# A change to a kernel

A Trainium2 kernel in Tile. Each change is traced through the code before it is run; then its result is given, and at the end why.

## The inputs

From the reference program:

~~~python
D_MODEL = 1024
BATCH = 1
SEQ = 1024
DEPTH = 1
HGRN_EXPAND = 128
HGRN_WIDTH = D_MODEL
HGRN_HEADS = HGRN_WIDTH // HGRN_EXPAND
HGRN_HEAD_V = HGRN_WIDTH // HGRN_HEADS
HGRN_CHUNK = 16
POOL_WINDOWS = (2, 4, 8, 16)
POOL_GROUPS = len(POOL_WINDOWS)
POOL_WIDTH = D_MODEL
POOL_GROUP_DIM = POOL_WIDTH // POOL_GROUPS
D_FF = 4 * D_MODEL
IN_COLS = 4 * HGRN_WIDTH + POOL_WIDTH + 2 * D_MODEL
DEEPNORM_ALPHA = (2.0 * DEPTH) ** 0.25
DEEPNORM_BETA = (8.0 * DEPTH) ** -0.25
LN_EPS = 1e-5
RMS_EPS = 1e-6
kernel_name = "hgrn2_multiscale_pool_gated_hybrid_deepnorm"
_drawn_inputs = setup_inputs
def setup_inputs(seed: int = 0) -> dict:
    key = jax.random.key(seed)
    ks = jax.random.split(key, 15)
    f32 = jnp.float32
    nrm = lambda k, s: jax.random.normal(k, s, f32)
    return {
        "x": nrm(ks[0], (BATCH, SEQ, D_MODEL)),
        "w_in": nrm(ks[1], (DEPTH, D_MODEL, IN_COLS)) * D_MODEL ** -0.5,
        "lb_logits": nrm(ks[2], (DEPTH + 1, HGRN_WIDTH)) * 0.5,
        "hgrn_norm_g": 1.0 + 0.05 * nrm(ks[3], (DEPTH, HGRN_WIDTH)),
        "w_a": nrm(ks[4], (DEPTH, HGRN_WIDTH, D_MODEL)) * HGRN_WIDTH ** -0.5,
        "w_pool": nrm(ks[5], (DEPTH, POOL_GROUPS, POOL_GROUP_DIM, POOL_GROUP_DIM)) * POOL_GROUP_DIM ** -0.5,
        "pool_scale": 1.0 + 0.05 * nrm(ks[6], (DEPTH, POOL_WIDTH)),
        "w_out": nrm(ks[7], (DEPTH, D_MODEL, D_MODEL)) * (D_MODEL ** -0.5) * DEEPNORM_BETA,
        "ln1_g": 1.0 + 0.05 * nrm(ks[8], (DEPTH, D_MODEL)),
        "ln1_b": 0.02 * nrm(ks[9], (DEPTH, D_MODEL)),
        "w_up": nrm(ks[10], (DEPTH, D_MODEL, D_FF)) * D_MODEL ** -0.5,
        "w_down": nrm(ks[11], (DEPTH, D_FF, D_MODEL)) * (D_FF ** -0.5) * DEEPNORM_BETA,
        "ln2_g": 1.0 + 0.05 * nrm(ks[12], (DEPTH, D_MODEL)),
        "ln2_b": 0.02 * nrm(ks[13], (DEPTH, D_MODEL)),
    }
def setup_inputs(seed=0):
    import zlib
    import numpy as np
    out = dict(_drawn_inputs(seed))
    spreads = {}
    factors = {'lb_logits': 6.24, 'hgrn_norm_g': 8.0, 'pool_scale': 4.593, 'ln1_b': 2.727, 'ln2_b': 2.755}
    for name, (base, spread) in spreads.items():
        noise = np.random.default_rng([zlib.crc32(name.encode()), seed]).standard_normal(out[name].shape)
        drawn = base * np.exp(spread * noise) if base else spread * noise
        out[name] = __import__('jax').numpy.asarray(drawn.astype(out[name].dtype))
    for name, factor in factors.items():
        out[name] = (out[name] * factor).astype(out[name].dtype)
    return out
~~~

## The kernel

This version passes the check below.

~~~python
import math
from contextlib import ExitStack
import concourse.bass as bass
import concourse.tile as tile
from concourse import mybir
from concourse.masks import make_identity
from concourse._compat import with_exitstack
F32 = mybir.dt.float32
F32R = mybir.dt.float32r
U32 = mybir.dt.uint32
AF = mybir.ActivationFunctionType
ALU = mybir.AluOpType
P = 128
S = 1024
D = 1024
FF = 4096
KT = D // P
HEADS = 8
HALF = 512
CH = HALF // P
SUB = 16
NB = HALF // SUB
HALO = 16
WINDOWS = (2, 4, 8, 16)
ALPHA = 2.0 ** 0.25
LN_EPS = 1e-5
RMS_EPS = 1e-6
QSCALE = float(P) ** -0.5
PSUM = bass.MemoryType.PSUM
@with_exitstack
def tile_hybrid_block(
    ctx: ExitStack,
    tc: tile.TileContext,
    x: bass.AP,
    w_in: bass.AP,
    lb_logits: bass.AP,
    hgrn_norm_g: bass.AP,
    w_a: bass.AP,
    w_pool: bass.AP,
    pool_scale: bass.AP,
    w_out: bass.AP,
    ln1_g: bass.AP,
    ln1_b: bass.AP,
    w_up: bass.AP,
    w_down: bass.AP,
    ln2_g: bass.AP,
    ln2_b: bass.AP,
    out: bass.AP,
):
    nc = tc.nc
    V, A, G, PE = nc.vector, nc.scalar, nc.gpsimd, nc.tensor
    x2, out2 = x[0], out[0]
    w_in, w_a, w_out, w_up, w_down, w_pool = (
        t[0] for t in (w_in, w_a, w_out, w_up, w_down, w_pool)
    )
    const = ctx.enter_context(tc.tile_pool(name="const", bufs=1))
    act = ctx.enter_context(tc.tile_pool(name="act", bufs=44))
    wp = ctx.enter_context(tc.tile_pool(name="wp", bufs=3))
    rows = ctx.enter_context(tc.tile_pool(name="rows", bufs=8))
    pp = ctx.enter_context(tc.tile_pool(name="pp", bufs=4, space=PSUM))
    seq = [0]
    def nm(s):
        seq[0] += 1
        return f"{s}_{seq[0]}"
    def act_tile():
        return act.tile([P, HALF], F32R, tag="act", name=nm("act"))
    def ps_tile(tag="pj", bufs=4):
        return pp.tile([P, HALF], F32, tag=tag, name=nm("ps_" + tag), bufs=bufs)
    def f(t):
        return t.bitcast(F32)
    def load_weight(src, shape, pool=None, tag="", bufs=3):
        n = shape[0] * shape[1]
        pool = pool or wp
        with tc.high_priority():
            raw = wp.tile([P, 1024], F32, tag="raw", name=nm("raw"), bufs=2)
            hi = pool.tile([P, 1024], F32R, tag=tag + "wh", name=nm("wh"), bufs=bufs)
            lo = pool.tile([P, 1024], F32R, tag=tag + "wl", name=nm("wl"), bufs=bufs)
            nc.sync.dma_start(out=raw[:, :n].rearrange("p (a b) -> p a b", b=shape[1]), in_=src)
            A.copy(hi[:, :n], raw[:, :n])
            V.tensor_sub(lo[:, :n], raw[:, :n], f(hi[:, :n]))
        return tuple(t[:, :n].rearrange("p (a b) -> p a b", b=shape[1]) for t in (hi, lo))
    def load_cols(src, c0, kt=KT, ncols=P):
        return load_weight(src[:, c0 : c0 + ncols].rearrange("(k p) c -> p k c", p=P), (kt, ncols))
    def load_rows(src, r0, **kw):
        return load_weight(src[r0 : r0 + P, :].rearrange("p (k c) -> p k c", c=HALF), (2, HALF), **kw)
    def mm3(ps, terms):
        n = len(terms)
        for i, (wh, wl, xh, xl) in enumerate(terms):
            PE.matmul(ps, wh, xh, start=i == 0, stop=False)
            PE.matmul(ps, wh, xl, start=False, stop=False)
            PE.matmul(ps, wl, xh, start=False, stop=i == n - 1)
    def split_act(src):
        hi, lo = act_tile(), act_tile()
        A.copy(hi, src)
        V.tensor_sub(lo, src, f(hi))
        return hi, lo
    ident = const.tile([P, P], F32, name="ident")
    make_identity(nc, ident)
    cmask = const.tile([P, P], F32, name="cmask")
    G.memset(cmask, 1.0)
    G.affine_select(
        out=cmask, in_=cmask, compare_op=ALU.is_ge, fill=0.0, base=0,
        pattern=[[1, P]], channel_multiplier=-1,
    )
    starts = const.tile([P, NB, SUB], F32, name="starts")
    G.memset(starts, 0.0)
    G.memset(starts[:, :, 0:1], 1.0)
    eps_rms = const.tile([P, 1], F32, name="eps_rms")
    G.memset(eps_rms, RMS_EPS)
    eps_ln = const.tile([P, 1], F32, name="eps_ln")
    G.memset(eps_ln, LN_EPS)
    inv_n = const.tile([P, HALO], F32, name="inv_n")
    for i in range(HALO):
        G.memset(inv_n[:, i : i + 1], 1.0 / (i + 1))
    att = [const.tile([P, CH, P], F32, name=f"att{i}") for i in range(2)]
    for t in att:
        G.memset(t, 0.0)
    xh = [[None] * KT for _ in range(2)]
    xl = [[None] * KT for _ in range(2)]
    def split_x(u, rt, th, tl):
        for k in range(KT):
            ps = ps_tile("tr", 2)
            for c in range(CH):
                PE.transpose(ps[:, c * P : (c + 1) * P], rt[c][:, k * P : (k + 1) * P], ident)
            th[u][k], tl[u][k] = split_act(ps)
    for u in range(2):
        rt = []
        for c in range(CH):
            xr = rows.tile([P, D], F32, tag="rows", name=nm("xr"))
            t = u * CH + c
            nc.sync.dma_start(out=xr, in_=x2[t * P : (t + 1) * P, :])
            rt.append(xr)
        split_x(u, rt, xh, xl)
    prm_r = const.tile([32, P], F32, name="prm_r")
    nc.sync.dma_start(out=prm_r[0:16, :], in_=lb_logits.rearrange("l (j p) -> (l j) p", p=P))
    nc.sync.dma_start(out=prm_r[16:24, :], in_=hgrn_norm_g[0].rearrange("(j p) -> j p", p=P))
    nc.sync.dma_start(out=prm_r[24:32, :], in_=pool_scale[0].rearrange("(j p) -> j p", p=P))
    prm = const.tile([P, 32], F32, name="prm")
    ps = ps_tile("tr", 2)
    PE.transpose(ps[:, 0:32], prm_r, ident[0:32, 0:32])
    V.tensor_copy(prm, ps[:, 0:32])
    g_col, pscale = prm[:, 16:24], prm[:, 24:32]
    lb = const.tile([P, 8], F32, name="lb")
    one_lb = const.tile([P, 8], F32, name="one_lb")
    e01 = const.tile([P, 16], F32, name="e01")
    V.tensor_max(lb, prm[:, 0:8], prm[:, 8:16])
    V.tensor_sub(e01[:, 0:8], prm[:, 0:8], lb)
    V.tensor_sub(e01[:, 8:16], prm[:, 8:16], lb)
    A.activation(e01, e01, AF.Exp)
    V.tensor_add(lb, e01[:, 0:8], e01[:, 8:16])
    V.reciprocal(lb, lb)
    V.tensor_mul(lb, lb, e01[:, 0:8])
    V.tensor_scalar(one_lb, lb, -1.0, 1.0, ALU.mult, ALU.add)
    with tc.tile_pool(name="tmp", bufs=1) as tmp:
        def tt(tag, bufs=1):
            return tmp.tile([P, HALF], F32, tag=tag, name=nm(tag), bufs=bufs)
        def tw(tag, bufs=1):
            return tmp.tile([P, HALO + HALF], F32, tag=tag, name=nm(tag), bufs=bufs)
        def small(tag, shape, bufs=2):
            return tmp.tile(shape, F32, tag=tag, name=nm(tag), bufs=bufs)
        def project(c0, evac):
            wh, wl = load_cols(w_in, c0)
            for u in range(2):
                ps = ps_tile()
                mm3(ps, [(wh[:, k], wl[:, k], xh[u][k], xl[u][k]) for k in range(KT)])
                with tc.high_priority():
                    evac(u, ps)
        def head_inputs(h):
            fs, qs, vs, og = [], [], [], []
            def ev_f(u, ps):
                t = tw("sig", 4)[:, :HALF]
                A.activation(t, ps, AF.Sigmoid)
                V.tensor_scalar(t, t, one_lb[:, h : h + 1], lb[:, h : h + 1], ALU.mult, ALU.add)
                fs.append(t)
            def ev_q(u, ps):
                t = tt("q", 3)
                A.activation(t, ps, AF.Sigmoid)
                V.scalar_tensor_tensor(t, ps, QSCALE, t, ALU.mult, ALU.mult)
                qs.append(t)
            def ev_v(u, ps):
                t = tt("tG")
                A.copy(t, ps)
                pt = ps_tile("tr", 2)
                for c in range(CH):
                    PE.transpose(pt[:, c * P : (c + 1) * P], t[:, c * P : (c + 1) * P], ident)
                t = tt("v", 3)
                A.copy(t, pt)
                vs.append(t)
            def ev_og(u, ps):
                t = tt("og", 3)
                A.activation(t, ps, AF.Sigmoid)
                og.append(t)
            project(1 * D + h * P, ev_f)
            project(0 * D + h * P, ev_q)
            project(2 * D + h * P, ev_v)
            project(3 * D + h * P, ev_og)
            return fs, qs, vs, og
        def blk(t):
            return t.rearrange("p (b s) -> p b s", s=SUB)
        def pair(t):
            return t.rearrange("p (b e s) -> p b e s", e=2, s=SUB)
        def half64(t, e):
            return t.rearrange("p (c e b s) -> p c e b s", e=2, b=2, s=2 * SUB)[:, :, e]
        def bc(a, shape):
            return a.unsqueeze(len(a.shape)).to_broadcast(shape)
        def hgrn(h, u, ft, q, v, og, state):
            fd = tt("tA")
            V.tensor_tensor_scan(fd, starts.rearrange("p b s -> p (b s)"), ft, 1.0, ALU.max, ALU.mult)
            V.tensor_scalar(ft, ft, -1.0, 1.0, ALU.mult, ALU.add)
            k = ft
            r = tt("tC")
            V.reciprocal(r, fd)
            T = small("T", [P, NB])
            G.tensor_copy(T, blk(fd)[:, :, SUB - 1])
            T2 = T.rearrange("p (b e) -> p b e", e=2)
            p32 = small("p32", [P, CH, 4])
            p32f = p32.rearrange("p c b -> p (c b)")
            G.tensor_mul(p32f, T2[:, :, 0], T2[:, :, 1])
            p64 = small("p64", [P, CH, 2])
            p32p = p32f.rearrange("p (b e) -> p b e", e=2)
            G.tensor_mul(p64.rearrange("p c e -> p (c e)"), p32p[:, :, 0], p32p[:, :, 1])
            dec = small("dec", [P, CH])
            G.tensor_mul(dec, p64[:, :, 0], p64[:, :, 1])
            eq = small("eq", [P, CH, 4])
            G.memset(eq[:, :, 0:1], 1.0)
            G.tensor_copy(eq[:, :, 1], p32[:, :, 0])
            G.tensor_copy(eq[:, :, 2], p64[:, :, 0])
            G.tensor_mul(eq[:, :, 3], p64[:, :, 0], p32[:, :, 2])
            ek = small("ek", [P, CH, 4])
            G.memset(ek[:, :, 3:4], 1.0)
            G.tensor_copy(ek[:, :, 2], p32[:, :, 3])
            G.tensor_copy(ek[:, :, 1], p64[:, :, 1])
            G.tensor_mul(ek[:, :, 0], p64[:, :, 1], p32[:, :, 1])
            V.tensor_mul(q, q, fd)
            kc = tt("tD")
            V.tensor_mul(kc, k, r)
            kr = tt("tE")
            V.tensor_mul(blk(kr), blk(kc), bc(T, [P, NB, SUB]))
            V.tensor_copy(pair(kc)[:, :, 0], pair(kr)[:, :, 0])
            qc = tt("tF")
            V.tensor_copy(pair(qc)[:, :, 1], pair(q)[:, :, 1])
            V.tensor_mul(
                pair(qc)[:, :, 0], pair(q)[:, :, 0],
                bc(pair(r)[:, :, 0, SUB - 1], [P, NB // 2, SUB]),
            )
            V.tensor_mul(pair(q)[:, :, 1], pair(q)[:, :, 1], bc(T2[:, :, 0], [P, NB // 2, SUB]))
            V.tensor_mul(pair(kr)[:, :, 0], pair(kr)[:, :, 0], bc(T2[:, :, 1], [P, NB // 2, SUB]))
            q64 = tmp.tile([P, CH, 2, 32], F32, tag="q64", name=nm("q64"))
            k64 = tmp.tile([P, CH, 2, 32], F32, tag="k64", name=nm("k64"))
            V.tensor_copy(q64[:, :, 0], half64(q, 1)[:, :, 0])
            V.tensor_mul(q64[:, :, 1], half64(q, 1)[:, :, 1], bc(p32[:, :, 2], [P, CH, 32]))
            V.tensor_copy(k64[:, :, 1], half64(kr, 0)[:, :, 1])
            V.tensor_mul(k64[:, :, 0], half64(kr, 0)[:, :, 0], bc(p32[:, :, 1], [P, CH, 32]))
            qi = tt("tA")
            b32 = lambda t: t.rearrange("p (b s) -> p b s", s=32)
            V.tensor_mul(b32(qi), b32(q), bc(eq.rearrange("p c b -> p (c b)"), [P, 16, 32]))
            ke = tt("tC")
            V.tensor_mul(b32(ke), b32(kr), bc(ek.rearrange("p c b -> p (c b)"), [P, 16, 32]))
            pt = ps_tile("tr", 2)
            for c in range(CH):
                PE.transpose(pt[:, c * P : (c + 1) * P], ke[:, c * P : (c + 1) * P], ident)
            ket = tt("tH")
            A.copy(ket, pt)
            ds = ps_tile("hg", 2)
            for c in range(CH):
                PE.matmul(ds[:, c * P : (c + 1) * P], ket[:, c * P : (c + 1) * P], v[:, c * P : (c + 1) * P], start=True, stop=True)
            st = tt("st", 2)
            for c in range(CH):
                o = st[:, c * P : (c + 1) * P]
                if state is None and c == 0:
                    V.tensor_copy(o, ds[:, 0:P])
                else:
                    prev = state[:, 3 * P :] if c == 0 else st[:, (c - 1) * P : c * P]
                    V.scalar_tensor_tensor(o, prev, dec[:, c : c + 1], ds[:, c * P : (c + 1) * P], ALU.mult, ALU.add)
            sc = ps_tile("hg", 2)
            for c in range(CH):
                w = slice(c * P, (c + 1) * P)
                PE.matmul(sc[:, w], kc[:, w], qc[:, w], start=True, stop=True)
            for c in range(CH):
                PE.matmul(
                    sc[0:64, c * P + 64 : (c + 1) * P],
                    k64[:, c].rearrange("p a b -> p (a b)"),
                    q64[:, c].rearrange("p a b -> p (a b)"),
                    start=True, stop=True,
                )
            for c in range(CH):
                for b in (0, 2):
                    lo = c * P + b * 32
                    PE.matmul(
                        sc[b * 32 : b * 32 + 32, lo + 32 : lo + 64],
                        kr[:, lo : lo + 32], q[:, lo + 32 : lo + 64], start=True, stop=True,
                    )
            at = att[(2 * h + u) % 2]
            V.copy_predicated(
                at, cmask.bitcast(U32).unsqueeze(1).to_broadcast([P, CH, P]),
                sc.rearrange("p (c t) -> p c t", t=P),
            )
            o = ps_tile("hg", 2)
            for c in range(CH):
                w = slice(c * P, (c + 1) * P)
                first = state is None and c == 0
                PE.matmul(o[:, w], at[:, c], v[:, w], start=True, stop=first)
                if not first:
                    prev = state[:, 3 * P :] if c == 0 else st[:, (c - 1) * P : c * P]
                    PE.matmul(o[:, w], qi[:, w], prev, start=False, stop=True)
            ss = small("ss", [P, CH])
            on = tt("tG")
            for c in range(CH):
                w = slice(c * P, (c + 1) * P)
                A.activation(on[:, w], o[:, w], AF.Square, accum_out=ss[:, c : c + 1])
            A.activation(ss, ss, AF.Sqrt, bias=eps_rms, scale=1.0 / P)
            V.reciprocal(ss, ss)
            for c in range(CH):
                w = slice(c * P, (c + 1) * P)
                A.activation(on[:, w], o[:, w], AF.Copy, scale=ss[:, c : c + 1])
            pt = ps_tile("tr", 2)
            for c in range(CH):
                PE.transpose(pt[:, c * P : (c + 1) * P], on[:, c * P : (c + 1) * P], ident)
            V.scalar_tensor_tensor(og, pt, g_col[:, h : h + 1], og, ALU.mult, ALU.mult)
            return st, split_act(og)
        m = [None] * 8
        def apply_w_a(hp, parts):
            ws = [load_rows(w_a, (hp + i) * P) for i in range(2)]
            for j in range(8):
                if m[j] is None:
                    m[j] = rows.tile([P, S], F32, tag="rows", name=nm("m"))
                for u in range(2):
                    ps = ps_tile()
                    mm3(ps, [
                        (*(w[:, j // CH, j % CH * P : (j % CH + 1) * P] for w in ws[i]), *parts[hp + i][u])
                        for i in range(2)
                    ])
                    mu = m[j][:, u * HALF : (u + 1) * HALF]
                    if hp == 0:
                        A.copy(mu, ps)
                    else:
                        V.tensor_add(mu, mu, ps)
        nxt = head_inputs(0)
        parts = {}
        for h in range(HEADS):
            fs, qs, vs, og = nxt
            state, parts[h] = None, []
            for u in range(2):
                state, hl = hgrn(h, u, fs[u], qs[u], vs[u], og[u], state)
                parts[h].append(hl)
            if h + 1 < HEADS:
                nxt = head_inputs(h + 1)
            if h >= 2 and h % 2 == 0:
                apply_w_a(h - 2, parts)
        def pool_inputs(g):
            pv = [[None, None], [None, None]]
            for i in range(2):
                def ev_pv(u, ps):
                    t = tw("sig", 4)
                    if u == 0:
                        G.memset(t[:, 0:HALO], 0.0)
                    else:
                        G.tensor_copy(t[:, 0:HALO], pv[i][0][:, HALF:])
                    A.copy(t[:, HALO:], ps)
                    pv[i][u] = t
                project(4 * D + (2 * g + i) * P, ev_pv)
            return pv
        pv = pool_inputs(0)
        apply_w_a(6, parts)
        merged = [[None] * KT for _ in range(2)]
        for g, win in enumerate(WINDOWS):
            if g:
                pv = pool_inputs(g)
            pl = [[None, None], [None, None]]
            for u in range(2):
                for i in range(2):
                    cur = pv[i][u]
                    for lev in range(g + 1):
                        s = 1 << lev
                        nx = tw("tA" if lev % 2 == 0 else "tC")
                        lo = 2 * s - 1
                        V.tensor_add(nx[:, lo:], cur[:, lo:], cur[:, lo - s : HALO + HALF - s])
                        cur = nx
                    pd = tt("tD")
                    V.scalar_tensor_tensor(pd, cur[:, HALO:], 1.0 / win, pv[i][u][:, HALO:], ALU.mult, ALU.subtract)
                    if u == 0:
                        V.tensor_mul(pd[:, : win - 1], cur[:, HALO : HALO + win - 1], inv_n[:, : win - 1])
                        V.tensor_sub(pd[:, : win - 1], pd[:, : win - 1], pv[i][u][:, HALO : HALO + win - 1])
                    hi = tmp.tile([P, HALF], F32R, tag="q", name=nm("plh"), bufs=3)
                    lo = tmp.tile([P, HALF], F32R, tag="v", name=nm("pll"), bufs=3)
                    A.copy(hi, pd)
                    V.tensor_sub(lo, pd, f(hi))
                    pl[u][i] = (hi, lo)
            wph, wpl = load_cols(w_pool[g], 0, kt=2, ncols=256)
            for i in range(2):
                j = 2 * g + i
                gb = [None, None]
                def ev_gb(u, ps):
                    gb[u] = tt("og", 3)
                    A.activation(gb[u], ps, AF.Sigmoid)
                def ev_ga(u, ps):
                    t = tt("tE")
                    A.activation(t, ps, AF.Sigmoid)
                    mu = m[j][:, u * HALF : (u + 1) * HALF]
                    V.tensor_mul(mu, mu, t)
                project(6 * D + j * P, ev_gb)
                project(5 * D + j * P, ev_ga)
                for u in range(2):
                    ps = ps_tile()
                    mm3(ps, [
                        (wph[:, c, i * P : (i + 1) * P], wpl[:, c, i * P : (i + 1) * P], *pl[u][c])
                        for c in range(2)
                    ])
                    V.scalar_tensor_tensor(gb[u], ps, pscale[:, j : j + 1], gb[u], ALU.mult, ALU.mult)
                    mu = m[j][:, u * HALF : (u + 1) * HALF]
                    V.tensor_add(mu, mu, gb[u])
                    merged[u][j] = split_act(mu)
    with tc.tile_pool(name="mlp", bufs=1) as mp:
        lng = {}
        for name, src in (("g1", ln1_g), ("b1", ln1_b), ("g2", ln2_g), ("b2", ln2_b)):
            lng[name] = mp.tile([P, D], F32, tag="ln_" + name[0], name="ln_" + name)
            nc.scalar.dma_start(out=lng[name], in_=src.to_broadcast([P, D]))
        def stats(t, cc, st):
            V.bn_stats(st[:, cc], t[:, cc * HALF : (cc + 1) * HALF])
        def layer_norm(t, st, gk, bk):
            mv = mp.tile([P, 4], F32, tag="lmv", name=nm("lmv"), bufs=4)
            V.bn_aggr(mv[:, 0:2], st)
            A.activation(mv[:, 2:3], mv[:, 1:2], AF.Sqrt, bias=eps_ln)
            V.reciprocal(mv[:, 2:3], mv[:, 2:3])
            V.tensor_scalar(mv[:, 3:4], mv[:, 0:1], mv[:, 2:3], -1.0, ALU.mult, ALU.mult)
            A.activation(t, t, AF.Identity, bias=mv[:, 3:4], scale=mv[:, 2:3])
            V.tensor_mul(t, t, lng[gk])
            G.tensor_add(t, t, lng[bk])
        def stat_tile():
            return mp.tile([P, 2, 6], F32, tag="lst", name=nm("lst"), bufs=8)
        moving = dict(pool=mp, tag="m", bufs=4)
        r = [None] * 8
        st1 = [None] * 8
        x1h = [[None] * KT for _ in range(2)]
        x1l = [[None] * KT for _ in range(2)]
        for cc in range(2):
            wo = []
            for k2 in range(0, KT, 2):
                hi, lo = load_weight(
                    w_out[k2 * P : (k2 + 2) * P, cc * HALF : (cc + 1) * HALF].rearrange("(k p) c -> p k c", p=P),
                    (2, HALF), **({} if cc == 0 and k2 < 6 else moving),
                )
                for k in range(2):
                    wo.append((hi[:, k], lo[:, k]))
            for t in range(8):
                u, c = divmod(t, CH)
                if cc == 0:
                    r[t] = rows.tile([P, D], F32, tag="rows", name=nm("r"))
                    st1[t] = stat_tile()
                    nc.sync.dma_start(out=r[t], in_=x2[t * P : (t + 1) * P, :])
                ps = ps_tile()
                w = slice(c * P, (c + 1) * P)
                mm3(ps, [(merged[u][k][0][:, w], merged[u][k][1][:, w], *wo[k]) for k in range(KT)])
                rc = r[t][:, cc * HALF : (cc + 1) * HALF]
                V.scalar_tensor_tensor(rc, rc, ALPHA, ps, ALU.mult, ALU.add)
                stats(r[t], cc, st1[t])
                if cc == 1:
                    layer_norm(r[t], st1[t], "g1", "b1")
                    if c == CH - 1:
                        split_x(u, r[u * CH : t + 1], x1h, x1l)
        def up(ws, u):
            hs = []
            for wh, wl in ws:
                ps = ps_tile()
                mm3(ps, [(wh[:, k], wl[:, k], x1h[u][k], x1l[u][k]) for k in range(KT)])
                with tc.high_priority():
                    rl = mp.tile([P, HALF], F32, tag="rl", name=nm("rl"), bufs=3)
                    A.activation(rl, ps, AF.Relu)
                    V.tensor_mul(rl, rl, rl)
                    hs.append(split_act(rl))
            return hs
        def down(hs, wd, u, first, last):
            for c in range(CH):
                t = u * CH + c
                w = slice(c * P, (c + 1) * P)
                st = stat_tile() if last else None
                for cc in range(2):
                    ps = ps_tile("hg" if cc else "pj", 2 if cc else 4)
                    mm3(ps, [
                        (hh[:, w], hl[:, w], wh[:, cc], wl[:, cc])
                        for (hh, hl), (wh, wl) in zip(hs, wd)
                    ])
                    y = r[t][:, cc * HALF : (cc + 1) * HALF]
                    if first:
                        V.scalar_tensor_tensor(y, y, ALPHA, ps, ALU.mult, ALU.add)
                    else:
                        V.tensor_add(y, y, ps)
                    if last:
                        stats(r[t], cc, st)
                if last:
                    layer_norm(r[t], st, "g2", "b2")
                    nc.sync.dma_start(out=out2[t * P : (t + 1) * P, :], in_=r[t])
        NF = 2
        blocks = [range(i, i + NF) for i in range(0, FF // P, NF)]
        for fb in blocks[:-2]:
            ws = [load_cols(w_up, i * P) for i in fb]
            hs = [up(ws, u) for u in range(2)]
            wd = [load_rows(w_down, i * P, **moving) for i in fb]
            for u in range(2):
                down(hs[u], wd, u, fb[0] == 0, False)
        ws = [load_cols(w_up, i * P) for i in blocks[-2]]
        hs = [up(ws, u) for u in range(2)]
        ws = [load_cols(w_up, i * P) for i in blocks[-1]]
        wd = [
            load_rows(w_down, i * P, **moving)
            for b in blocks[-2:] for i in b
        ]
        for u in range(2):
            hs[u] += up(ws, u)
            down(hs[u], wd, u, False, True)
_INS = [
    "x", "w_in", "lb_logits", "hgrn_norm_g", "w_a", "w_pool", "pool_scale", "w_out",
    "ln1_g", "ln1_b", "w_up", "w_down", "ln2_g", "ln2_b",
]
_OUTS = [((1, 1024, 1024), "float32")]
def kernel(**inputs):
    import numpy as _np
    import concourse.bacc as _bacc
    import concourse.tile as _tile
    from concourse import mybir as _mybir
    from concourse.bass_utils import run_bass_kernel_spmd as _run
    nc = _bacc.Bacc("TRN2", target_bir_lowering=False, num_devices=1)
    arrays, args = {}, []
    for name in _INS:
        a = _np.ascontiguousarray(inputs[name])
        arrays[f"in_{name}_dram"] = a
        args.append(nc.dram_tensor(f"in_{name}_dram", a.shape, _mybir.dt.from_np(a.dtype), kind="ExternalInput").ap())
    for i, (shape, dtype) in enumerate(_OUTS):
        dt = _mybir.dt.from_np(_np.dtype(dtype))
        args.append(nc.dram_tensor(f"out_{i}_dram", shape, dt, kind="ExternalOutput").ap())
    with _tile.TileContext(nc) as tc:
        tile_hybrid_block(tc, *args)
    r = _run(nc, [arrays], core_ids=[0])
    got = tuple(r.results[0][f"out_{i}_dram"] for i in range(len(_OUTS)))
    return got[0]
~~~

## The check

Each version is built for the chip and then run in the instruction-level simulator with its race detector on. The run must end, and the outputs must be finite and agree with the reference within bounds. A version can fail by a data race, a semaphore race, a deadlock, NaN or inf, wrong values, a read of memory that it has not written, or a refusal by the build. The simulator fills memory that was never written with NaN and refuses most reads of bytes that still belong to an earlier tile. Tile gives a tile its slot at its first write; tiles of one tag take their slots in the order in which the code first writes them, while other ready work may be reordered; a deadlock over slots is found when the kernel is built.

## Change 1, to the kernel above

~~~diff
--- before.py
+++ after.py
@@ -1,5 +1,5 @@
 import math
-from contextlib import ExitStack
+from contextlib import ExitStack, nullcontext
 import concourse.bass as bass
 import concourse.tile as tile
 from concourse import mybir
@@ -54,7 +54,7 @@
         t[0] for t in (w_in, w_a, w_out, w_up, w_down, w_pool)
     )
     const = ctx.enter_context(tc.tile_pool(name="const", bufs=1))
-    act = ctx.enter_context(tc.tile_pool(name="act", bufs=44))
+    act = ctx.enter_context(tc.tile_pool(name="act", bufs=42))
     wp = ctx.enter_context(tc.tile_pool(name="wp", bufs=3))
     rows = ctx.enter_context(tc.tile_pool(name="rows", bufs=8))
     pp = ctx.enter_context(tc.tile_pool(name="pp", bufs=4, space=PSUM))
@@ -68,10 +68,10 @@
         return pp.tile([P, HALF], F32, tag=tag, name=nm("ps_" + tag), bufs=bufs)
     def f(t):
         return t.bitcast(F32)
-    def load_weight(src, shape, pool=None, tag="", bufs=3):
+    def load_weight(src, shape, pool=None, tag="", bufs=3, urgent=True):
         n = shape[0] * shape[1]
         pool = pool or wp
-        with tc.high_priority():
+        with tc.high_priority() if urgent else nullcontext():
             raw = wp.tile([P, 1024], F32, tag="raw", name=nm("raw"), bufs=2)
             hi = pool.tile([P, 1024], F32R, tag=tag + "wh", name=nm("wh"), bufs=bufs)
             lo = pool.tile([P, 1024], F32R, tag=tag + "wl", name=nm("wl"), bufs=bufs)
@@ -79,8 +79,8 @@
             A.copy(hi[:, :n], raw[:, :n])
             V.tensor_sub(lo[:, :n], raw[:, :n], f(hi[:, :n]))
         return tuple(t[:, :n].rearrange("p (a b) -> p a b", b=shape[1]) for t in (hi, lo))
-    def load_cols(src, c0, kt=KT, ncols=P):
-        return load_weight(src[:, c0 : c0 + ncols].rearrange("(k p) c -> p k c", p=P), (kt, ncols))
+    def load_cols(src, c0, kt=KT, ncols=P, **kw):
+        return load_weight(src[:, c0 : c0 + ncols].rearrange("(k p) c -> p k c", p=P), (kt, ncols), **kw)
     def load_rows(src, r0, **kw):
         return load_weight(src[r0 : r0 + P, :].rearrange("p (k c) -> p k c", c=HALF), (2, HALF), **kw)
     def mm3(ps, terms):
@@ -117,20 +117,26 @@
         G.memset(t, 0.0)
     xh = [[None] * KT for _ in range(2)]
     xl = [[None] * KT for _ in range(2)]
-    def split_x(u, rt, th, tl):
+    def split_x(u, rt, th, tl, step=CH, banks=False):
         for k in range(KT):
-            ps = ps_tile("tr", 2)
-            for c in range(CH):
-                PE.transpose(ps[:, c * P : (c + 1) * P], rt[c][:, k * P : (k + 1) * P], ident)
-            th[u][k], tl[u][k] = split_act(ps)
-    for u in range(2):
-        rt = []
-        for c in range(CH):
-            xr = rows.tile([P, D], F32, tag="rows", name=nm("xr"))
-            t = u * CH + c
-            nc.sync.dma_start(out=xr, in_=x2[t * P : (t + 1) * P, :])
-            rt.append(xr)
-        split_x(u, rt, xh, xl)
+            th[u][k], tl[u][k] = act_tile(), act_tile()
+        for c0 in range(0, CH, step):
+            w = slice(c0 * P, (c0 + step) * P)
+            for k in range(KT):
+                ps = ps_tile("hg" if k % 2 and banks else "tr", 2)
+                for c in range(c0, c0 + step):
+                    PE.transpose(ps[:, c * P : (c + 1) * P], rt[c][:, k * P : (k + 1) * P], ident)
+                A.copy(th[u][k][:, w], ps[:, w])
+                V.tensor_sub(tl[u][k][:, w], ps[:, w], f(th[u][k][:, w]))
+    rt = []
+    for t in range(8):
+        rt.append(rows.tile([P, D], F32, tag="rows", name=nm("xr")))
+        nc.sync.dma_start(out=rt[t], in_=x2[t * P : (t + 1) * P, :])
+        if t == 1:
+            early = {D: load_cols(w_in, D, urgent=False)}
+    split_x(0, rt[:CH], xh, xl, 2, True)
+    early[0] = load_cols(w_in, 0, urgent=False)
+    split_x(1, rt[CH:], xh, xl, CH, True)
     prm_r = const.tile([32, P], F32, name="prm_r")
     nc.sync.dma_start(out=prm_r[0:16, :], in_=lb_logits.rearrange("l (j p) -> (l j) p", p=P))
     nc.sync.dma_start(out=prm_r[16:24, :], in_=hgrn_norm_g[0].rearrange("(j p) -> j p", p=P))
@@ -159,14 +165,16 @@
         def small(tag, shape, bufs=2):
             return tmp.tile(shape, F32, tag=tag, name=nm(tag), bufs=bufs)
         def project(c0, evac):
-            wh, wl = load_cols(w_in, c0)
+            wh, wl = early[c0] if c0 in early else load_cols(w_in, c0)
             for u in range(2):
                 ps = ps_tile()
-                mm3(ps, [(wh[:, k], wl[:, k], xh[u][k], xl[u][k]) for k in range(KT)])
+                n = HALF // 2 if c0 in early and u == 0 else HALF
+                for w in (slice(i, i + n) for i in range(0, HALF, n)):
+                    mm3(ps[:, w], [(wh[:, k], wl[:, k], xh[u][k][:, w], xl[u][k][:, w]) for k in range(KT)])
                 with tc.high_priority():
                     evac(u, ps)
         def head_inputs(h):
-            fs, qs, vs, og = [], [], [], []
+            fs, qs, og = [], [], []
             def ev_f(u, ps):
                 t = tw("sig", 4)[:, :HALF]
                 A.activation(t, ps, AF.Sigmoid)
@@ -177,24 +185,36 @@
                 A.activation(t, ps, AF.Sigmoid)
                 V.scalar_tensor_tensor(t, ps, QSCALE, t, ALU.mult, ALU.mult)
                 qs.append(t)
-            def ev_v(u, ps):
-                t = tt("tG")
-                A.copy(t, ps)
-                pt = ps_tile("tr", 2)
-                for c in range(CH):
-                    PE.transpose(pt[:, c * P : (c + 1) * P], t[:, c * P : (c + 1) * P], ident)
-                t = tt("v", 3)
-                A.copy(t, pt)
-                vs.append(t)
             def ev_og(u, ps):
                 t = tt("og", 3)
                 A.activation(t, ps, AF.Sigmoid)
                 og.append(t)
             project(1 * D + h * P, ev_f)
             project(0 * D + h * P, ev_q)
-            project(2 * D + h * P, ev_v)
             project(3 * D + h * P, ev_og)
-            return fs, qs, vs, og
+            return fs, qs, og
+        def pair_values(h):
+            ws = [
+                load_weight(
+                    w_in[k4 * P : (k4 + 4) * P, 2 * D + h * P : 2 * D + (h + 2) * P].rearrange("(k p) c -> p k c", p=P),
+                    (4, 2 * P),
+                )
+                for k4 in (0, 4)
+            ]
+            vs = []
+            for u in range(2):
+                v = tmp.tile([P, CH, 2, P], F32, tag="v", name=nm("v"), bufs=3)
+                vs.append(v)
+                for c2 in range(0, CH, 2):
+                    ps = ps_tile()
+                    for c in range(2):
+                        w = slice((c2 + c) * P, (c2 + c + 1) * P)
+                        mm3(ps[:, c * 2 * P : (c + 1) * 2 * P], [
+                            (xh[u][k][:, w], xl[u][k][:, w], *(wt[:, k % 4] for wt in ws[k // 4])) for k in range(KT)
+                        ])
+                    with tc.high_priority():
+                        A.copy(v[:, c2 : c2 + 2].rearrange("p c h d -> p (c h d)"), ps)
+            return vs
         def blk(t):
             return t.rearrange("p (b s) -> p b s", s=SUB)
         def pair(t):
@@ -263,7 +283,7 @@
             A.copy(ket, pt)
             ds = ps_tile("hg", 2)
             for c in range(CH):
-                PE.matmul(ds[:, c * P : (c + 1) * P], ket[:, c * P : (c + 1) * P], v[:, c * P : (c + 1) * P], start=True, stop=True)
+                PE.matmul(ds[:, c * P : (c + 1) * P], ket[:, c * P : (c + 1) * P], v[:, c, h % 2], start=True, stop=True)
             st = tt("st", 2)
             for c in range(CH):
                 o = st[:, c * P : (c + 1) * P]
@@ -299,12 +319,12 @@
             for c in range(CH):
                 w = slice(c * P, (c + 1) * P)
                 first = state is None and c == 0
-                PE.matmul(o[:, w], at[:, c], v[:, w], start=True, stop=first)
+                PE.matmul(o[:, w], at[:, c], v[:, c, h % 2], start=True, stop=first)
                 if not first:
                     prev = state[:, 3 * P :] if c == 0 else st[:, (c - 1) * P : c * P]
                     PE.matmul(o[:, w], qi[:, w], prev, start=False, stop=True)
             ss = small("ss", [P, CH])
-            on = tt("tG")
+            on = tt("tH")
             for c in range(CH):
                 w = slice(c * P, (c + 1) * P)
                 A.activation(on[:, w], o[:, w], AF.Square, accum_out=ss[:, c : c + 1])
@@ -336,15 +356,20 @@
                     else:
                         V.tensor_add(mu, mu, ps)
         nxt = head_inputs(0)
+        vs_nxt = pair_values(0)
         parts = {}
         for h in range(HEADS):
-            fs, qs, vs, og = nxt
+            fs, qs, og = nxt
+            if h % 2 == 0:
+                vs = vs_nxt
             state, parts[h] = None, []
             for u in range(2):
                 state, hl = hgrn(h, u, fs[u], qs[u], vs[u], og[u], state)
                 parts[h].append(hl)
             if h + 1 < HEADS:
                 nxt = head_inputs(h + 1)
+                if h % 2:
+                    vs_nxt = pair_values(h + 1)
             if h >= 2 and h % 2 == 0:
                 apply_w_a(h - 2, parts)
         def pool_inputs(g):
@@ -381,8 +406,8 @@
                     if u == 0:
                         V.tensor_mul(pd[:, : win - 1], cur[:, HALO : HALO + win - 1], inv_n[:, : win - 1])
                         V.tensor_sub(pd[:, : win - 1], pd[:, : win - 1], pv[i][u][:, HALO : HALO + win - 1])
-                    hi = tmp.tile([P, HALF], F32R, tag="q", name=nm("plh"), bufs=3)
-                    lo = tmp.tile([P, HALF], F32R, tag="v", name=nm("pll"), bufs=3)
+                    hl = tmp.tile([P, 2, HALF], F32R, tag="v", name=nm("pl"), bufs=3)
+                    hi, lo = hl[:, 0], hl[:, 1]
                     A.copy(hi, pd)
                     V.tensor_sub(lo, pd, f(hi))
                     pl[u][i] = (hi, lo)
~~~

### Trace

**Step 1. Hunks in order.**
- The import adds `nullcontext`.
- `act` goes from 44 to 42 slots of 2048 B.
- `load_weight` gets `urgent`, and `load_cols` forwards keywords.
- `split_x` makes its act tiles first, works in column steps, and may alternate PSUM tags `tr` and `hg`. The x loads become eight rows tiles, and `early` holds two weight loads.
- `project` takes early weights and splits N=512 into two 256 halves for u=0.
- `ev_v` and tag `tG` go. `pair_values` writes `v` as [P,4,2,128] for two heads.
- `hgrn` reads `v[:, c, h % 2]`, and `on` moves to `tH`.
- The head loop carries `vs` for two heads.
- The pool tiles `hi`, `lo` become halves of one `v` tile; previously they used `q` and `v`.

**Step 2. Space.** Before, in bytes per partition: act 90112, wp 32768, rows 32768, const about 8000, tmp about 48320. That is about 211970 against about 208 KiB, so the exact delta matters. `v` grows from 3×2048 to 3×4096, +6144. act gives −4096 and `tG` −2048. The delta is 0 bytes. The mlp pool (8192 + 32768 + 6144 + about 500) replaces tmp and is smaller. PSUM remains pj 4, tr 2, hg 2, which is 8 banks.

**Step 3. split_x, first call.** u=0, step 2: for c0=0 the slice is 0:256, transposes fill columns 0..255, and `A.copy(th[u][k][:, w], ps[:, w])` reads exactly those. For c0=2 a new PSUM tile gets columns 256..511 only, and the reads use the same `w`. No unwritten column is read. Tile objects are made th0, tl0, th1, ... and first written in that order. After both steps each act tile has all 512 columns. The x1 calls use the defaults: one step, tag `tr`, as before.

**Step 4. Early weights.** Keys are D and 0. `project(1*D + h*P)` meets D only at h=0; `project(0*D + h*P)` reaches 896 at most, so 0 only at h=0. The other calls start at 3D or higher. Both loads precede every other `wh` write, so they take two of three slots, and the 3D load takes the third. `early` is filled before `project` runs. `nullcontext()` is a valid context. No stale handle is read later.

**Step 5. Two accumulation groups in one bank.** In `project`, group 0:256 and then 256:512 share a bank; in `pair_values` so do c=0 and c=1. A `start=True` of the second clears the bits of the whole bank × quadrants, as the Trainium skill's PSUM page states. Could the second start run while the first group waits, for example for `ws[1]` at k=4? Two TensorE instructions in one bank of a tile keep queue order under Tile, so c=0's 24 matmuls end before c=1's start. MATMULs complete in program order, and the cleared bits leave the finished data alone. The evacuation reads the full bank after both.

**Step 6. Values of pair_values.** The load takes rows k4·128..+512 and 256 columns, giving [P,4,256], n=1024, exactly raw's width. The terms are (xh, xl, wh, wl) with stationary [128,128] and moving [128,256], both F32R. The product is x-chunkᵀᵀ·w, i.e. tokens × (h,d), which lands at `ps[:, c*256:...]`. The destination `v[:, c2:c2+2]` flattens (c h d) contiguously to 512. `v[:, c, h % 2]` is thus tokens × 128 values of head h, what the removed transpose gave. In `mm3` the products are xh·wh, xh·wl, xl·wh: the same three.

**Step 7. Lifetime of v.** Heads 0,1 use v slots 0,1. `pair_values(2)` comes at h=1 after `hgrn(1)`: u=0 takes slot 2, and u=1 needs slot 0, whose last reader is `hgrn(1, 0)`, already written. `vs = vs_nxt` occurs at even h only. At h=7 no further pair is made.

**Step 8. tH.** `ket` is read by the ds matmuls, then `on` takes the single slot, is read by the transposes, and the next `ket` follows. Nothing between needs both: `ket` is dead before `on` is written.

**Step 9. act slots while heads run.** x holds 32. Heads 0 and 1 make 40, head 2 u=0 makes 42, and head 2 u=1 wants 44. Is this a cycle? Its split waits for `apply_w_a(0)`, which follows `head_inputs(3)`. That needs og tile h3u1, which reuses h2u0's og slot; h2u0's split holds the 41st and 42nd slots, so it runs. `sig` has 4 slots, and the `q` tiles of head 2 were read before the split. `apply_w_a(0)` needs parts 0 and 1, two wh slots after head 3's, pj, and rows freed by x. None needs h2u1's split. It frees 8 tiles, and the split proceeds. Heads 4 and 6 repeat this with `apply_w_a(2)` and `(4)`. `head_inputs(4)` and `pair_values(4)` follow in tag order and do not stand before it.

**Step 10. act in the pool phase.** After `apply_w_a(6)`, 10 slots are free: merged j=0, j=1 and j=2 u=0. The j=2 u=1 split waits until x is released after the last projections. Those need og, tE, wh and m, none held by the waiting splits, since `V.tensor_add(mu, mu, gb[u])` already frees gb. Ready work passes the blocked split, and x's 32 slots then serve the rest.

**Step 11. pl tiles.** Four pairs per g share three slots. pl[1][1] waits for pl[0][0], last read by i=1, u=0. Meanwhile i=0, u=1 holds one pj bank with its group open; the other three banks carry i=1's projections and its u=0 product. i=1's second gb takes the og slot freed by i=0, u=0. So pl[0][0] is released and pl[1][1] written. Joining `hi` and `lo` leaves the same last readers. tD and tE do not close a cycle.

**Step 12. act in the MLP.** x1 u=0 takes its 16 tiles from the 10 free slots and merged[0]'s 16 freed after t=3. Middle blocks hold 32+8=40. In the tail, hs of blocks[-2] gives 40, and the first pair of blocks[-1] u=0 gives 42. The second pair would be 44. `down` cannot free anything yet, because it needs that pair. The second pair's matmuls into `ps`, however, are the last readers of x1h[0] and x1l[0]; they run before `split_act(rl)` and need no act slot. Sixteen slots come free and the split proceeds. u=1 then has room.

**Step 13. Weighing.** The riskiest change is act at 42, which falls below the 44 wanted in three places. The closing lines are `apply_w_a(h - 2, parts)`, which is independent of the blocked split, and in the tail `mm3(ps, [... x1h[u][k], x1l[u][k]) ...])`, which frees x1[0] first. Space nets to zero, and values and layouts agree. The forecast is a pass, with the remaining risk in slot scheduling.

Verdict before the run: it passes the check (chance of passing: 86 in 100).

### Result

The version passed the check.

## Why change 1 passed

A near version deadlocked:

~~~text
DeadlockException: Deadlock detected!
Tile r_1098_6852 (needed by I-6854, InstDMACopy from kernel.py::468) is waiting for a slot of tag 'rows' of pool 'rows' (bufs=8); all of that tag's slots are held by m_328_2121, m_331_2138, m_334_2155, m_337_2172, m_340_2189, m_343_2206, m_346_2223, m_349_2240.
Tile pl_808_5082 (needed by I-5083, InstTensorCopy from kernel.py::404) is waiting for a slot of tag 'v' of pool 'tmp' (bufs=2); all of that tag's slots are held by pl_802_5066, pl_805_5075.
Tile tD_810_5087 (needed by I-5088, InstTensorScalarPtr from kernel.py::398) is waiting for a slot of tag 'tD' of pool 'tmp' (bufs=1); all of that tag's slots are held by tD_807_5080.
[cut]
~~~

From that version to this one (the hunks that bear on the fault; 6 others are left out):

~~~diff
--- before.py
+++ after.py
@@ -12,5 +12,4 @@
 ALU = mybir.AluOpType
 P = 128
-VB = 2
 S = 1024
 D = 1024
@@ -197,5 +204,5 @@
             vs = []
             for u in range(2):
-                v = tmp.tile([P, CH, 2, P], F32, tag="v", name=nm("v"), bufs=VB)
+                v = tmp.tile([P, CH, 2, P], F32, tag="v", name=nm("v"), bufs=3)
                 vs.append(v)
                 for c2 in range(0, CH, 2):
@@ -400,5 +407,5 @@
                         V.tensor_mul(pd[:, : win - 1], cur[:, HALO : HALO + win - 1], inv_n[:, : win - 1])
                         V.tensor_sub(pd[:, : win - 1], pd[:, : win - 1], pv[i][u][:, HALO : HALO + win - 1])
-                    hl = tmp.tile([P, 2, HALF], F32R, tag="v", name=nm("pl"), bufs=VB)
+                    hl = tmp.tile([P, 2, HALF], F32R, tag="v", name=nm("pl"), bufs=3)
                     hi, lo = hl[:, 0], hl[:, 1]
                     A.copy(hi, pd)
~~~

The place that could most easily have broken is the pooling loop. It makes four `pl` tiles per group, and the products are taken in the order (i=0,u=0), (i=0,u=1), (i=1,u=0), (i=1,u=1). Both products of u=0 read `pl[0][0]` and `pl[0][1]`, so neither is free until (i=1,u=0) has run.

The deciding line is `tag="v", name=nm("pl"), bufs=3`. The third slot lets `pl[1][0]` be written. The c=0 term of (i=0,u=1) can then write its `pj` bank first. Later `pj` tiles follow, (i=1,u=0) runs, and `pl[1][1]` gets a slot.

The near version set `VB = 2`. Its message shows `pl_808_5082` waiting while `pl_802_5066` and `pl_805_5075` hold both slots. `tD_810_5087` waits behind `tD_807_5080`, the source of `pl_808`. Name steps of three mean one window level, hence g=0. The blocked `pj` order is the likely closing link, since the message is cut. `r_1098_6852` waiting on `m` is downstream.

The rule, first writes within a tag in code order, comes from the stated checker rules. The kernel before the change had three slots each for `plh` and `pll`.

On a chip. No chip run of this version is shown, and a pass in the simulator leaves that open.

The trace in hindsight. The forecast was right, and step 11 decided it: "holds one pj bank with its group open" is what the third slot allows. It asserted "tD and tE do not close a cycle" without tracing; the pass settles that doubt for three slots. 

Step 13 is false in "the 44 wanted in three places": in code order the pooling phase reaches 32 x tiles plus the 28 merged tiles of j=0 to j=6, 60, before the last projections release x, as step 10's wait for x implies. Step 13 also ranked `act` above the `v` slots, though the part of the near version's message that is shown names `v` and not `act`.

Step 2's delta (+6144 −4096 −2048 = 0) and steps 9 and 12's counts of 40, 42 and 44 recount correctly. The pass settles the open slot doubts at `act` 42.

To carry over. When tiles are merged under one tag or its slot count changes, list the last reader of each live tile, and, where those readers come behind the next first write in the PSUM tag's code order, check that the tile needed for that write can get a slot before those readers run.
